# A change to a kernel

A Trainium2 kernel in raw Bass. Each change is traced through the code before it is run; then its result is given, and at the end why.

## The inputs

From the reference program:

~~~python
D_MODEL = 1024
BATCH = 1
SEQ = 1024
DEPTH = 1
CHUNK = 64
NORM_EPS = 1e-6
MIX_WIDTH = D_MODEL
POOL_WIDTH = MIX_WIDTH // 2
POOL_WINDOWS = (2, 4, 8, 16)
POOL_GROUPS = len(POOL_WINDOWS)
POOL_GROUP_DIM = POOL_WIDTH // POOL_GROUPS
GDN_HEAD_DIM = 128
GDN_WIDTH = MIX_WIDTH - POOL_WIDTH
GDN_HEADS = GDN_WIDTH // GDN_HEAD_DIM
CONV_WIDTH = 4
SPLIT_POINTS = (POOL_WIDTH, POOL_WIDTH + GDN_WIDTH, POOL_WIDTH + 2 * GDN_WIDTH, POOL_WIDTH + 3 * GDN_WIDTH, POOL_WIDTH + 4 * GDN_WIDTH, POOL_WIDTH + 4 * GDN_WIDTH + GDN_HEADS)
IN_PROJ_COLS = POOL_WIDTH + 4 * GDN_WIDTH + 2 * GDN_HEADS
PEER_HEADS = 8
PEER_N_KEYS = 128
PEER_N_EXPERTS = PEER_N_KEYS * PEER_N_KEYS
PEER_QUERY_DIM = 256
PEER_HALF = PEER_QUERY_DIM // 2
PEER_TOPK = 16
PEER_TOKEN_BLOCK = 128
kernel_name = "hybrid_pool_gdn_peer_block"
~~~

The reference program's inputs, by name, type and shape:

~~~text
x: float32 [1, 1024, 1024]
norm_mix_gain: float32 [1, 1024]
w_in: float32 [1, 1024, 2568]
conv_w: float32 [1, 4, 1536]
a_log: float32 [1, 4]
dt_bias: float32 [1, 4]
gdn_out_gain: float32 [1, 128]
w_pool: float32 [1, 4, 128, 128]
b_pool: float32 [1, 4, 128]
pool_scale: float32 [1, 512]
w_out: float32 [1, 1024, 1024]
norm_ffn_gain: float32 [1, 1024]
peer_w_query: float32 [1, 1024, 2048]
peer_sub_keys_1: float32 [1, 8, 128, 128]
peer_sub_keys_2: float32 [1, 8, 128, 128]
peer_expert_u: float32 [1, 16384, 1024]
peer_expert_v: float32 [1, 16384, 1024]
norm_final_gain: float32 [1024]
~~~

## The kernel

This version passes the check below. Parts that the changes do not touch are left out, as marked.

~~~python
from contextlib import ExitStack, contextmanager
import numpy as np
import concourse.bass as bass
from concourse import mybir
P = 128
SEQ, DM = 1024, 1024
TILES = SEQ // P
DB = DM // P
CHUNK = 64
HALF = 512
HEADS = 4
HD = 128
POOL_WINDOWS = (2, 4, 8, 16)
PAD = 16
TAPS = 4
EPS = 1e-6
PHEADS, NKEYS, TOPK = 8, 128, 16
QD = 2 * P
PICKS = PHEADS * TOPK
LEVELS = (2, 4, 8, 16, 32)
RING = 8
FRONT = 4
PASS = 2
UNITS = 16
Z_UNIT = UNITS
GROWTH = ([(0, u) for u in (*range(12), Z_UNIT, Z_UNIT + 1, Z_UNIT + 2, Z_UNIT + 3, *range(12, 16))] +
          [(1, u) for u in (*range(12), Z_UNIT, Z_UNIT + 1, *range(12, 16))])
GROWN = len(GROWTH)
PASS_FIRST = [GROWTH.index((0, 0)), GROWTH.index((1, 0)), GROWN]
FIRST_WINDOW = PHEADS - 3
ZW = 2 * P + 4
LOW = -3.0e38
WORK = 9888 - 1024
EXTRA = 3110
DIAGS = 8
class Chain:
    def __init__(self, engine, sem):
        self.engine, self.sem, self.base, self.n = engine, sem, 0, 0
    def mark(self, instruction):
        self.n += 1
        instruction.then_inc(self.sem, 1)
    def settle(self):
        self.engine.wait_ge(self.sem, self.base + self.n)
    def link(self, instruction):
        self.mark(instruction)
        self.settle()
    @contextmanager
    def loop(self, first, end, links):
        base, n = self.base, self.n
        with self.engine.Fori(first, end) as i:
            if links:
                self.base, self.n = i * links + (base + n - first * links), 0
            yield i
            assert self.n - (0 if links else n) == links, f"the body makes {self.n} links"
        self.base, self.n = base, n + (end - first) * links
class Cut:
    def __init__(self, ap):
        self.ap, self.at = ap, 0
    def __call__(self, cols):
        self.at += cols
        assert self.at <= self.ap.shape[1], (self.at, self.ap.shape)
        return self.ap[:, self.at - cols:self.at]
def constants():
    j, i = np.arange(P)[:, None], np.arange(P)[None, :]
    same = (j // CHUNK) == (i // CHUNK)
    level = np.where(j == i, len(LEVELS) + 2, 0)
    for n, s in enumerate((1,) + LEVELS):
        level = level + (n + 1) * ((j // (2 * s) == i // (2 * s)) & (j % (2 * s) < s) & (i % (2 * s) >= s))
    cols = [j == i, np.broadcast_to(np.arange(TOPK), (P, TOPK)), (j % CHUNK) == i[:, :CHUNK], np.ones((P, P)), level, same & (j <= i), same & (j > i)]
    for w in POOL_WINDOWS:
        cols.append(np.broadcast_to(1.0 / np.minimum(np.arange(PAD) + 1, w), (P, PAD)))
    return np.concatenate([c.astype(np.float32) for c in cols], axis=1)
N_KEPT = P + TOPK + CHUNK
N_MARKS = 2 * P
N_MASKS = 2 * P + len(POOL_WINDOWS) * PAD
def build(nc, a, out):
    F32, I32, U32 = mybir.dt.float32, mybir.dt.int32, mybir.dt.uint32
    ALU, ACT, AX = mybir.AluOpType, mybir.ActivationFunctionType, mybir.AxisListType
    PE, V, A, G = nc.tensor, nc.vector, nc.scalar, nc.gpsimd
    ds = bass.ds
    top = ExitStack()
    def sb(name, cols, dtype=F32):
        return top.enter_context(nc.sbuf_tensor(name, [P, cols], dtype))[:, :]
    def sem(name):
        return top.enter_context(nc.semaphore(name))
    def per_head(ap):
        return ap.rearrange("p (h c) -> p h c", h=HEADS)
    def over_heads(ap):
        return ap.unsqueeze(1).to_broadcast([P, HEADS, P])
    def over_cols(ap, cols=P):
        return ap.unsqueeze(2).to_broadcast([ap.shape[0], ap.shape[1], cols])
    with top:
        bank = [top.enter_context(nc.psum_tensor(f"bank{n}", [P, HALF], F32))[:, :] for n in range(8)]
        vc = Chain(V, sem("vector_chain"))
        kept = sb("kept", N_KEPT)
        ident, iota, pair_ident = kept[:, 0:P], kept[:, P:P + TOPK], kept[:, P + TOPK:]
        x_all = sb("x_all", TILES * DM)
        gain_cols = sb("gain_cols", 2 * DB)
        stat = sb("stat", 32)
        eps_col = sb("eps_col", 1)
        late = sb("late", 2 * 8 * DM)
        ring_mem = sb("ring_mem", RING * 2 * DM + EXTRA)
        work = sb("work", WORK)
        w_out = x_all
        w_score = late
        FS, PW = FRONT * P, PASS * P
        qkv_t = late[:, 0:12 * FS]
        z_all = ring_mem[:, 0:TILES * HALF]
        o_all = ring_mem[:, TILES * HALF:2 * TILES * HALF]
        hn_t = ring_mem[:, 2 * TILES * HALF:2 * TILES * HALF + DB * SEQ]
        TH = TILES * HEADS
        lasting = Cut(work)
        marks = lasting(N_MARKS)
        ones, level = marks[:, 0:P], marks[:, P:]
        log_dec, log_sum, beta, beta_dec, dec_end = (lasting(TH) for _ in range(5))
        out_gain = lasting(2)[:, 0:1]
        o_stat = [lasting(8) for _ in range(2)]
        ends = [lasting(4) for _ in range(2)]
        grow = Cut(ring_mem[:, RING * 2 * DM:])
        hn_now = grow(DB * PW)
        raw_now, sum_now, unit_now = (grow(PAD + PW) for _ in range(3))
        w_pool_now, history, small = grow(P), grow(62), grow(56)
        mix = Cut(work[:, lasting.at:])
        masks = mix(2 * P)
        causal, after = masks[:, 0:P], masks[:, P:2 * P]
        inv_count = late[:, 12 * SEQ - 2 * P:12 * SEQ - 2 * P + len(POOL_WINDOWS) * PAD]
        b_pool, pool_scale = small[:, 48:52], small[:, 52:56]
        per_head_in = mix(8)
        a_log, dt_bias = per_head_in[:, 0:4], per_head_in[:, 4:8]
        ab_all = mix(TILES * 8)
        pool_t = o_all[:, 0:4 * FS]
        def kept_history(u):
            if u < 12:
                return history[:, 3 * u:3 * u + 3]
            n = POOL_WINDOWS[u - 12] - 1
            return history[:, 36 + n - (u - 11):36 + n - (u - 11) + n]
        early = Cut(late[:, 0:12 * SEQ])
        wz, gain_mix, hn, junk = early(DB * 2 * ZW), early(DM), early(DM), early(DM)
        hn_tile = [early(DM) for _ in range(4)]
        wc = [late[:, 12 * SEQ + n * DM:12 * SEQ + (n + 1) * DM] for n in range(4)]
        wc_in = [sem(f"wc_in{n}") for n in range(4)]
        x_in = [sem(f"x_in{n}") for n in range(TILES - 2)]
        x_first_in, x_second_in, eps_set, const_in, wz_in, small_in, gains_in = (
            sem(n) for n in ("x_first_in", "x_second_in", "eps_set", "const_in", "wz_in", "small_in", "gains_in"))
        sq_made, ms_made, root_made, rstd_made = (sem(n) for n in ("sumsq_made", "mean_made", "root_made", "rstd_made"))
        hn_made, turned, tile_kept, z_made, z_kept, hn_kept = (
            sem(n) for n in ("hn_made", "hn_turned", "hn_tile_kept", "z_made", "z_kept", "hn_kept"))
        ORDER = (0, 4, 1, 5, 2, 6, 3, 7)
        PAIRS = TILES // 2
        def z_banks(p):
            return bank[(2, 6)[p % 2]], bank[(3, 7)[p % 2]], bank[4 + p % 2]
        with nc.Block() as block:
            @block.sync
            def _(sp):
                sp.dma_start(x_all[:, 0:DM], a["x"][0:P, :]).then_inc(x_first_in, 16)
                sp.dma_start(gain_mix, a["gain_mix"].partition_broadcast(P)).then_inc(const_in, 16)
                sp.dma_start(kept, a["constants"][:, 0:N_KEPT]).then_inc(const_in, 16)
                sp.dma_start(x_all[:, ORDER[1] * DM:(ORDER[1] + 1) * DM], a["x"][ORDER[1] * P:(ORDER[1] + 1) * P, :]).then_inc(x_second_in, 16)
                sp.dma_start(wz, a["wz"]).then_inc(wz_in, 16)
                for t in ORDER[2:]:
                    sp.dma_start(x_all[:, t * DM:(t + 1) * DM], a["x"][t * P:(t + 1) * P, :]).then_inc(x_in[ORDER.index(t) - 2], 16)
                sp.dma_start(marks, a["constants"][:, N_KEPT:N_KEPT + N_MARKS]).then_inc(small_in, 16)
                sp.dma_start(masks, a["constants"][:, N_KEPT + N_MARKS:N_KEPT + N_MARKS + 2 * P]).then_inc(small_in, 16)
                sp.dma_start(inv_count, a["constants"][:, N_KEPT + N_MARKS + 2 * P:]).then_inc(small_in, 16)
                sp.dma_start(small, a["per_channel"]).then_inc(small_in, 16)
                sp.dma_start(per_head_in, a["per_head"].partition_broadcast(P)).then_inc(small_in, 16)
                sp.dma_start(out_gain, a["out_gain"]).then_inc(small_in, 16)
                sp.dma_start(gain_cols, a["gain_cols"]).then_inc(gains_in, 16)
                for s in range(4):
                    sp.dma_start(wc[s], a["wc"][4 + s, :, :]).then_inc(wc_in[s], 16)
            @block.scalar
            def _(act):
                def root_mean(n):
                    if n > 1:
                        act.wait_ge(x_in[n - 2], 16)
                    A.activation(junk, x_all[:, ORDER[n] * DM:(ORDER[n] + 1) * DM], ACT.Square, accum_out=stat[:, n:n + 1]).then_inc(sq_made, 1)
                    act.wait_ge(ms_made, n + 1)
                    A.activation(stat[:, n + 16:n + 17], stat[:, n + 8:n + 9], ACT.Sqrt).then_inc(root_made, 1)
                def keep(n):
                    act.wait_ge(turned, n + 1)
                    if n > 3:
                        act.wait_ge(z_made, (n - 4) // 2 + 1)
                        act.wait_ge(hn_kept, n - 3)
                    A.activation(hn_tile[n % 4][:, 0:HALF], bank[0], ACT.Copy)
                    A.activation(hn_tile[n % 4][:, HALF:DM], bank[1], ACT.Copy).then_inc(tile_kept, 1)
                def keep_z(p):
                    act.wait_ge(z_made, p + 1)
                    first, second, other = z_banks(p)
                    t = ORDER[2 * p]
                    A.activation(z_all[:, t * HALF:t * HALF + 2 * P], first[:, 0:2 * P], ACT.Copy)
                    A.activation(ab_all[:, t * 8:t * 8 + 4], first[:, 2 * P:ZW], ACT.Copy)
                    A.activation(ab_all[:, t * 8 + 4:t * 8 + 8], second[:, 0:4], ACT.Copy)
                    A.activation(z_all[:, t * HALF + 2 * P:(t + 1) * HALF], second[:, 4:ZW], ACT.Copy)
                    t = ORDER[2 * p + 1]
                    if t >= FRONT + PASS:
                        A.activation(z_all[:, t * HALF + 2 * P:(t + 1) * HALF], other[:, 8:8 + 2 * P], ACT.Copy)
                    A.activation(ab_all[:, t * 8:t * 8 + 8], other[:, 0:8], ACT.Copy).then_inc(z_kept, 1)
                act.wait_ge(eps_set, 1)
                A.activation(stat[:, 31:32], eps_col, ACT.Sqrt)
                act.wait_ge(x_first_in, 16)
                root_mean(0)
                act.wait_ge(x_second_in, 16)
                root_mean(1)
                for n in range(TILES):
                    keep(n)
                    if n + 2 < TILES:
                        root_mean(n + 2)
                    if n > 2 and n % 2 == 1:
                        keep_z((n - 3) // 2)
                keep_z(PAIRS - 1)
            @block.vector
            def _(dve):
                def mean(n):
                    dve.wait_ge(sq_made, n + 1)
                    V.tensor_scalar(stat[:, n + 8:n + 9], stat[:, n:n + 1], 1.0 / DM, EPS, ALU.mult, ALU.add).then_inc(ms_made, 1)
                def scale(n):
                    dve.wait_ge(root_made, n + 1)
                    V.reciprocal(stat[:, n + 24:n + 25], stat[:, n + 16:n + 17]).then_inc(rstd_made, 1)
                def norm(n):
                    dve.wait_ge(rstd_made, n + 1)
                    if n > 0:
                        dve.wait_ge(turned, n)
                    V.scalar_tensor_tensor(hn, x_all[:, ORDER[n] * DM:(ORDER[n] + 1) * DM], stat[:, n + 24:n + 25],
                                           gain_mix, ALU.mult, ALU.mult).then_inc(hn_made, 1)
                V.memset(eps_col, EPS).then_inc(eps_set, 1)
                mean(0)
                scale(0)
                dve.wait_ge(const_in, 32)
                norm(0)
                mean(1)
                scale(1)
                for n in range(1, TILES):
                    norm(n)
                    if n + 1 < TILES:
                        mean(n + 1)
                        scale(n + 1)
            @block.tensor
            def _(pe):
                def turn(n):
                    pe.wait_ge(hn_made, n + 1)
                    if n > 0:
                        pe.wait_ge(tile_kept, n)
                    for d in range(DB):
                        m = PE.transpose(bank[d // 4][:, (d % 4) * P:(d % 4 + 1) * P], hn[:, d * P:(d + 1) * P], ident)
                    m.then_inc(turned, 1)
                def project_z(p, half):
                    if half == 0:
                        pe.wait_ge(tile_kept, 2 * p + 2)
                        if p > 1:
                            pe.wait_ge(z_kept, p - 1)
                    first, second, other = z_banks(p)
                    cols = slice(2 * P, 2 * P + 8) if ORDER[2 * p + 1] < FRONT + PASS else slice(2 * P, 2 * ZW)
                    n = cols.stop - cols.start
                    for d in range(half * 4, half * 4 + 4):
                        at = hn_tile[2 * p % 4][:, d * P:(d + 1) * P]
                        w = wz[:, 2 * d * ZW:2 * (d + 1) * ZW]
                        PE.matmul(first[:, 0:ZW], at, w[:, 0:ZW], start=(d == 0), stop=(d == DB - 1))
                        PE.matmul(second[:, 0:ZW], at, w[:, ZW:], start=(d == 0), stop=(d == DB - 1))
                        m = PE.matmul(other[:, 0:n], hn_tile[(2 * p + 1) % 4][:, d * P:(d + 1) * P], w[:, cols], start=(d == 0), stop=(d == DB - 1))
                    if half == 1:
                        m.then_inc(z_made, 1)
                pe.wait_ge(const_in, 32)
                turn(0)
                turn(1)
                turn(2)
                pe.wait_ge(wz_in, 16)
                for p in range(PAIRS):
                    project_z(p, 0)
                    if 2 * p + 3 < TILES:
                        turn(2 * p + 3)
                    project_z(p, 1)
                    if 2 * p + 4 < TILES:
                        turn(2 * p + 4)
            @block.gpsimd
            def _(pool):
                for n in range(TILES):
                    pool.wait_ge(tile_kept, n + 1)
                    G.tensor_copy(hn_t.rearrange("p (d s) -> p d s", d=DB)[:, :, ORDER[n] * P:(ORDER[n] + 1) * P],
                                  hn_tile[n % 4].rearrange("p (d s) -> p d s", d=DB)).then_inc(hn_kept, 1)
        spare, rest = Cut(late[:, 12 * FS:12 * SEQ]), Cut(work[:, lasting.at + mix.at:])
        square = [spare(FS)]
        raw = [spare(PAD + FS) for _ in range(2)]
        root = [spare(FS) for _ in range(2)]
        y = [spare(PAD + FS) for _ in range(2)]
        square.append(spare(FS))
        spare(192)
        diff = [spare(FS) for _ in range(2)]
        w_pool = spare(4 * P)
        front_tile = work[:, lasting.at + DM:lasting.at + DM + HALF]
        SOON = 14
        BEGUN = 4
        sp_a, sp_b, sp_c = (rest(TH) for _ in range(3))
        exp_sum = sp_a
        b_raw = ab_all.rearrange("p (t c) -> p t c", t=TILES)[:, :, 0:HEADS]
        a_raw = ab_all.rearrange("p (t c) -> p t c", t=TILES)[:, :, HEADS:2 * HEADS]
        def by_tile(ap):
            return ap.rearrange("p (t h) -> p t h", t=TILES)
        def over_tiles(ap):
            return ap.unsqueeze(1).to_broadcast([P, TILES, HEADS])
        w_out_in = sem("w_out_in")
        pool_w_in, proj_made, raw_kept, sums_made, silu_made, pooled, pool_kept, pads_made = (
            sem(n) for n in ("pool_w_in", "proj_made", "raw_kept", "sums_made", "silu_made", "pooled", "pool_kept", "pads_made"))
        kept_tiles = nc.dram_tensor("kept_tiles", (3, TILES, 2, P, 2 * P), F32).ap()
        z_tiles = nc.dram_tensor("z_tiles", (TILES, 2, P, 2 * P), F32).ap()
        pool_tiles = nc.dram_tensor("pool_tiles", (TILES, P, HALF), F32).ap()
        hn_tiles = nc.dram_tensor("hn_tiles", ((TILES - FRONT) // PASS, P, DB * PW), F32).ap()
        z_silu, z_stored, pool_stored, qkv_stored, hn_stored = (sem(n) for n in ("z_silu", "z_stored", "pool_stored", "qkv_stored", "hn_stored"))
        square_made, square_sum, norm_root, normed = (sem(n) for n in ("square_made", "square_sum", "norm_root", "qk_normed"))
        soft_in, soft_e, soft_l, dec_made, sums_done, exps_done = (
            sem(n) for n in ("softplus_in", "softplus_exp", "softplus_log", "log_decay_made", "decay_sums_made", "decay_exps_made"))
        with nc.Block() as block:
            @block.sync
            def _(sp):
                sp.dma_start(w_pool, a["w_pool"]).then_inc(pool_w_in, 16)
                for n in range((TILES - FRONT) // PASS):
                    first = FS + n * PW
                    sp.dma_start(hn_tiles[n, :, :].rearrange("p (d s) -> p d s", d=DB),
                                 hn_t.rearrange("p (d s) -> p d s", d=DB)[:, :, first:first + PW]).then_inc(hn_stored, 16)
                def store_kept(u):
                    if u < 8:
                        sp.wait_ge(normed, u + 1)
                    else:
                        sp.wait_ge(silu_made, u + 1)
                    b, h = u % 4 // 2, u % 2
                    sp.dma_start(kept_tiles[u // 4, 1:FRONT, b, :, h * P:(h + 1) * P].rearrange("t p k -> p t k"),
                                 qkv_t[:, u * FS + P:(u + 1) * FS].rearrange("p (t k) -> p t k", t=FRONT - 1)).then_inc(qkv_stored, 16)
                sp.dma_start(w_out, a["w_out"]).then_inc(w_out_in, 16)
                for u in range(4, UNITS):
                    sp.wait_ge(proj_made, u - 3)
                    sp.dma_start(wc[u % 4], a["wc"][(u + 4) % UNITS, :, :]).then_inc(wc_in[u % 4], 16)
                    if u in (8, 9, 10):
                        sp.wait_ge(z_silu, 3)
                        b, tiles = ((0, slice(0, FRONT)), (1, slice(0, FRONT)), (1, slice(FRONT + PASS, TILES)))[u - 8]
                        sp.dma_start(z_tiles[tiles, b, :, :].rearrange("t p k -> p t k"),
                                     z_all.rearrange("p (t k) -> p t k", t=TILES)[:, tiles, b * 2 * P:(b + 1) * 2 * P]).then_inc(z_stored, 16)
                    if u >= 8:
                        store_kept(u - 8)
                for u in range(8, 12):
                    store_kept(u)
                sp.wait_ge(z_stored, 16 * 3)
            @block.tensor
            def _(pe):
                def project(u):
                    pe.wait_ge(wc_in[u % 4], 16 * (u // 4 + 1))
                    if u > 3:
                        pe.wait_ge(raw_kept, u - 3)
                    for d in range(DB):
                        m = PE.matmul(bank[u % 4], wc[u % 4][:, d * P:(d + 1) * P], hn_t[:, d * SEQ:d * SEQ + FS],
                                      start=(d == 0), stop=(d == DB - 1))
                    m.then_inc(proj_made, 1)
                def second(u):
                    if u < 8:
                        pe.wait_ge(square_made, u + 1)
                        if u > 1:
                            pe.wait_ge(norm_root, u - 1)
                        PE.matmul(bank[4 + u % 2], ones, square[u % 2], start=True, stop=True).then_inc(square_sum, 1)
                    elif u >= 12:
                        g = u - 12
                        pe.wait_ge(pool_w_in, 16)
                        pe.wait_ge(sums_made, u + 1)
                        if g > 1:
                            pe.wait_ge(pool_kept, g - 1)
                        PE.matmul(bank[4 + g % 2], w_pool[:, g * P:(g + 1) * P], diff[g % 2], start=True, stop=True).then_inc(pooled, 1)
                project(0)
                project(1)
                pe.wait_ge(small_in, 96)
                pe.wait_ge(dec_made, 1)
                PE.matmul(bank[6][:, 0:TH], causal, log_dec, start=True, stop=True)
                PE.matmul(bank[6][:, TH:2 * TH], after, log_dec, start=True, stop=True).then_inc(sums_done, 1)
                for u in range(2, SOON):
                    project(u)
                    second(u - 2)
                pe.wait_ge(wc_in[SOON % 4], 16 * (SOON // 4 + 1))
                pe.wait_ge(raw_kept, SOON - 3)
                for d in range(BEGUN):
                    m = PE.matmul(bank[SOON % 4], wc[SOON % 4][:, d * P:(d + 1) * P], hn_t[:, d * SEQ:d * SEQ + FS],
                                  start=(d == 0), stop=(d == DB - 1))
                if BEGUN == DB:
                    m.then_inc(proj_made, 1)
                second(SOON - 2)
            @block.scalar
            def _(act):
                def keep_raw(u):
                    act.wait_ge(proj_made, u + 1)
                    if u > 1:
                        act.wait_ge(sums_made, u - 1)
                    old = kept_history(u)
                    A.activation(old, bank[u % 4][:, FS - old.shape[1]:], ACT.Copy)
                    A.activation(raw[u % 2][:, PAD:], bank[u % 4], ACT.Copy).then_inc(raw_kept, 1)
                def silu(u):
                    act.wait_ge(sums_made, u + 1)
                    at = qkv_t[:, u * FS:(u + 1) * FS]
                    A.activation(at, y[u % 2][:, PAD:], ACT.Silu).then_inc(silu_made, 1)
                    if u < 8:
                        act.wait_ge(silu_made, u + 1)
                        if u > 1:
                            act.wait_ge(square_sum, u - 1)
                        A.activation(square[u % 2], at, ACT.Square).then_inc(square_made, 1)
                def norm_sqrt(u):
                    act.wait_ge(square_sum, u + 1)
                    if u > 1:
                        act.wait_ge(normed, u - 1)
                    A.activation(root[u % 2], bank[4 + u % 2], ACT.Sqrt, bias=eps_col).then_inc(norm_root, 1)
                act.wait_ge(small_in, 96)
                A.activation(stat[:, 0:HEADS], a_log, ACT.Exp).then_inc(soft_e, 1)
                A.activation(by_tile(beta), b_raw, ACT.Exp, scale=-1.0).then_inc(soft_e, 1)
                act.wait_ge(soft_in, 1)
                A.activation(sp_b, sp_b, ACT.Exp).then_inc(soft_e, 1)
                act.wait_ge(soft_e, 3)
                A.activation(sp_c, sp_b, ACT.Ln, bias=1.0).then_inc(soft_l, 1)
                act.wait_ge(pads_made, 1)
                keep_raw(0)
                keep_raw(1)
                act.wait_ge(sums_done, 1)
                A.activation(exp_sum, bank[6][:, 0:TH], ACT.Exp)
                A.activation(dec_end, bank[6][:, TH:2 * TH], ACT.Exp).then_inc(exps_done, 1)
                silu(0)
                for u in range(2, SOON):
                    keep_raw(u)
                    if u - 1 < 12:
                        silu(u - 1)
                    if 2 <= u < 4:
                        part = z_all[:, (u - 2) * DM:(u - 1) * DM]
                        A.activation(part, part, ACT.Silu).then_inc(z_silu, 1)
                    if u == 4:
                        part = z_all.rearrange("p (t k) -> p t k", t=TILES)[:, FRONT + PASS:, 2 * P:]
                        A.activation(part, part, ACT.Silu).then_inc(z_silu, 1)
                    if u - 2 < 8:
                        norm_sqrt(u - 2)
            @block.vector
            def _(dve):
                def conv(u):
                    dve.wait_ge(raw_kept, u + 1)
                    if u > 1:
                        dve.wait_ge(silu_made, u - 1)
                    dst = y[u % 2][:, PAD:]
                    taps = [small[:, u * 4 + k:u * 4 + k + 1] for k in range(TAPS)]
                    vc.link(V.tensor_scalar(dst, raw[u % 2][:, PAD:], taps[TAPS - 1], None, ALU.mult))
                    for k in range(1, TAPS):
                        m = V.scalar_tensor_tensor(dst, raw[u % 2][:, PAD - k:PAD + FS - k], taps[TAPS - 1 - k], dst, ALU.mult, ALU.add)
                        if k < TAPS - 1:
                            vc.link(m)
                        else:
                            m.then_inc(sums_made, 1)
                def norm(u):
                    dve.wait_ge(norm_root, u + 1)
                    vc.link(V.reciprocal(root[u % 2], root[u % 2]))
                    at = qkv_t[:, u * FS:(u + 1) * FS]
                    V.tensor_tensor(at, at, root[u % 2], ALU.mult).then_inc(normed, 1)
                def pool_sums(g):
                    u, window = 12 + g, POOL_WINDOWS[g]
                    dve.wait_ge(raw_kept, u + 1)
                    if g == 0:
                        dve.wait_ge(silu_made, 12)
                    src, reach, n = raw[u % 2], 1, 0
                    while reach < window:
                        dst = y[n % 2]
                        vc.link(V.tensor_tensor(dst[:, PAD:], src[:, PAD:], src[:, PAD - reach:PAD + FS - reach], ALU.add))
                        src, reach, n = dst, 2 * reach, n + 1
                    if g > 1:
                        dve.wait_ge(pooled, g - 1)
                    vc.link(V.scalar_tensor_tensor(diff[g % 2], src[:, PAD:], 1.0 / window, raw[u % 2][:, PAD:], ALU.mult, ALU.subtract))
                    vc.link(V.tensor_tensor(diff[g % 2][:, 0:PAD], src[:, PAD:2 * PAD], inv_count[:, g * PAD:(g + 1) * PAD], ALU.mult))
                    V.tensor_tensor(diff[g % 2][:, 0:PAD], diff[g % 2][:, 0:PAD], raw[u % 2][:, PAD:2 * PAD], ALU.subtract).then_inc(sums_made, 1)
                    dve.wait_ge(sums_made, u + 1)
                def pool_out(g):
                    dve.wait_ge(pooled, g + 1)
                    V.tensor_scalar(front_tile[:, g * P:(g + 1) * P], bank[4 + g % 2][:, 0:P],
                                    b_pool[:, g:g + 1], pool_scale[:, g:g + 1], ALU.add, ALU.mult)
                    V.tensor_scalar(pool_t[:, g * FS + P:(g + 1) * FS], bank[4 + g % 2][:, P:],
                                    b_pool[:, g:g + 1], pool_scale[:, g:g + 1], ALU.add, ALU.mult).then_inc(pool_kept, 1)
                dve.wait_ge(small_in, 96)
                vc.link(V.tensor_tensor(by_tile(sp_a), a_raw, over_tiles(dt_bias), ALU.add))
                vc.link(V.tensor_scalar(sp_b, sp_a, -1.0, None, ALU.mult))
                V.tensor_tensor(sp_b, sp_b, sp_a, ALU.min).then_inc(soft_in, 1)
                dve.wait_ge(soft_e, 3)
                vc.link(V.tensor_scalar(beta, beta, 1.0, None, ALU.add))
                vc.link(V.reciprocal(beta, beta))
                dve.wait_ge(soft_l, 1)
                vc.link(V.scalar_tensor_tensor(sp_c, sp_a, 0.0, sp_c, ALU.max, ALU.add))
                V.scalar_tensor_tensor(by_tile(log_dec), by_tile(sp_c), -1.0, over_tiles(stat[:, 0:HEADS]), ALU.mult, ALU.mult).then_inc(dec_made, 1)
                dve.wait_ge(pads_made, 1)
                conv(0)
                dve.wait_ge(exps_done, 1)
                vc.link(V.tensor_copy(log_sum, bank[6][:, 0:TH]))
                vc.link(V.tensor_tensor(beta_dec, beta, exp_sum, ALU.mult))
                conv(1)
                for u in range(2, SOON):
                    if u < 12:
                        conv(u)
                    else:
# ... lines 492 to 496 left out
            def _(pool):
                for buf in (raw[0], raw[1], y[0]):
                    G.memset(buf[:, 0:PAD], 0.0)
                G.memset(y[1][:, 0:PAD], 0.0).then_inc(pads_made, 1)
        mixed_out, x_tile_in = sem("mixed_out"), sem("x_tile_in")
        cut = Cut(work[:, lasting.at:])
# ... lines 503 to 519 left out
        NL, Q_SCALE, W = len(LEVELS), HD ** -0.5, 2 * P
        class Places:
            def __init__(self, take, banks, stats):
                (self.dec, self.row, self.solve, self.scores, self.v_beta, self.k_beta, self.keys, self.q_dec,
                 self.inv_t) = (take(W) for _ in range(9))
                self.half = [b[:, n * W:(n + 1) * W] for b in banks for n in range(2)]
                self.sums, self.means, self.roots, self.rstds = (o_stat[stats][:, 2 * n:2 * n + 2] for n in range(4))
                self.ends = ends[stats]
# ... lines 528 to 536 left out
        def place(u):
            return places[1 if u == 1 else 0]
        def nth(u, i, each):
            return 2 * i + u + 1 if u < 2 else each * u + i + 1
        def pair(ap):
            return ap.rearrange("p (h c) -> p h c", h=2)
        def over_pair(ap):
            return ap.unsqueeze(1).to_broadcast([P, 2, P])
        def raw(u, kind):
            if u < 2:
                return raw_t[:, kind, 2 * u:2 * u + 2, 0:P]
            at = place(u)
            return pair((at.q_dec, at.inv_t, at.keys)[kind])
# ... lines 550 to 553 left out
        D = {n: sem("d_" + n) for n in names}
# ... lines 555 to 557 left out
        X = {n: sem("x_" + n) for n in names}
        names = ("hn_in", "weights_in", "w_pool_in", "projected", "history_read", "raw_kept", "summed", "silu_made", "square_made",
                 "second", "root_made", "done", "stored")
        U = {n: sem("u_" + n) for n in names}
# ... lines 562 to 564 left out
        B = {n: sem("b_" + n) for n in begin_names}
        key_product, w_score_kept, state_zero = sem("key_product"), sem("w_score_kept"), sem("state_zero")
        STEPS = 35
        FIRST_SLOT = (13, 45)
        WEIGHTS = 17 - BEGUN
        HALVES = 4 * PHEADS
        PROJECT = (75, 77, 80, 82)
        RESIDUAL, NEXT_SUM, NEXT_MEAN, NEXT_ROOT, QUERY, TURN, TURNED = 84, 85, 86, 87, 88, 89, 91
        FFN_GAIN, FIN_GAIN = 86, 8
        SCORES = TOPK - 3
        AHEAD = 2
        FRONT_HEADS = AHEAD + 1
        FRONT_HALVES = 4 * FRONT_HEADS
        FIRST_POOL = 26 - BEGUN
        FIRST_GAIN = 31
        LATE_SLOTS = (6, 8, 10, 12)
# ... lines 581 to 584 left out
        def deltas(q, n):
            return [(q - first, 2 * n + b) for b, first in enumerate(FIRST_SLOT) if 0 <= q - first < STEPS]
        def window(w):
            return w + FIRST_WINDOW
        def weights_place(w):
            return h_now if 1 <= window(w) % PHEADS <= 4 else idle_place
        def load_late(w):
            return window(w) % PHEADS == 5 or 12 <= GROWTH[w - 1][1] < Z_UNIT
        def squares(units):
            return sum(u < 8 for _, u in GROWTH[:units])
        def silus(units):
            return sum(u < 12 for _, u in GROWTH[:units])
        def seconds(units):
            return squares(units) + pools(units)
        def pools(units):
            return sum(12 <= u < Z_UNIT for _, u in GROWTH[:units])
        def sums(units):
            return sum(u < Z_UNIT for _, u in GROWTH[:units])
        def growth(w):
            return GROWTH[w] if 0 <= w < GROWN else (None, None)
        def turn_place(u):
            return place(u).half[4]
        def half_weight(n):
            j, s, part = n // 4, n // 2 % 2, n % 2
            return j, s, part, bank[(2, 7)[part] if n < 4 else (3, 7)[part] if n < FRONT_HALVES else 2]
        def query_buffer(n):
            return n if n < 2 * FRONT_HEADS else 2 * FRONT_HEADS + n % 2
        def loads_before(n):
            return 0 if n < 2 * FRONT_HEADS else (n - 2 * FRONT_HEADS) // 2
        def late_half(t, j, k):
            if t == 0 and k in LATE_SLOTS and j + FRONT_HEADS < PHEADS:
                return 4 * (j + FRONT_HEADS) + LATE_SLOTS.index(k)
            return None
        def mixed_bank(t, half):
            return bank[half] if t > 0 else bank[7 - 5 * half]
        with nc.Block() as block:
# ... lines 621 to 639 left out
                def load_x(t):
                    if t > 0:
                        sp.wait_ge(X["h_used"], t)
                        if t > 1:
                            sp.wait_ge(X["f_sumsq"], t - 1)
                        w = t * PHEADS - 4 - FIRST_WINDOW
                        if 0 <= w < GROWN:
                            sp.wait_ge(U["projected"], w + 1)
                    sp.dma_start(h_now, a["x"][t * P:(t + 1) * P, :]).then_inc(x_tile_in, 16)
                def load_pool(t):
                    if t >= FRONT:
                        sp.wait_ge(U["stored"], 16 * PASS_FIRST[(t - FRONT) // PASS + 1])
                    if t > 1:
                        sp.wait_ge(X["out_stored"], 16 * (t - 1))
                    sp.dma_start(hf_tile[t % 2][:, 0:HALF], pool_tiles[t, :, :]).then_inc(X["mixed_in"], 16)
                def store(t):
                    sp.wait_ge(X["out_made"], t + 1)
                    sp.dma_start(out[t * P:(t + 1) * P, :], hf_tile[t % 2]).then_inc(X["out_stored"], 16)
                def load_query(n):
                    at = query_buffer(n)
                    if loads_before(n) > 0:
                        sp.wait_ge(key_product, 2 * (n - 1))
                    sp.dma_start(w_query[at], a["w_query"][n, :, :]).then_inc(w_query_in[at], 16)
                def load_keys(u):
                    sp.wait_ge(D["uw_made"], u)
                    if u // 2 >= FRONT:
                        sp.wait_ge(U["stored"], 16 * (PASS_FIRST[(u // 2 - FRONT) // PASS] + 8))
                    sp.dma_start(place(u).inv_t, kept_tiles[1, u // 2, u % 2, :, :]).then_inc(D["k_in"], 16)
                def load_others(u):
                    sp.wait_ge(D["o_made"], u)
                    if u // 2 >= FRONT:
                        sp.wait_ge(U["stored"], 16 * (PASS_FIRST[(u // 2 - FRONT) // PASS] + 13))
                    sp.dma_start(place(u).q_dec, kept_tiles[0, u // 2, u % 2, :, :]).then_inc(D["qv_in"], 16)
                    sp.dma_start(place(u).keys, kept_tiles[2, u // 2, u % 2, :, :]).then_inc(D["qv_in"], 16)
                def load_z(u):
                    sp.wait_ge(D["ws_made"], nth(u, 1, 2))
                    n = (u // 2 - FRONT) // PASS
                    if n >= 0 and (n, Z_UNIT + u % 2 * 2) in GROWTH:
                        sp.wait_ge(U["stored"], 16 * (GROWTH.index((n, Z_UNIT + u % 2 * 2)) + 2))
                    sp.dma_start(place(u).k_beta, z_tiles[u // 2, u % 2, :, :]).then_inc(D["z_in"], 16)
# ... lines 680 to 729 left out
            def _(act):
# ... lines 731 to 764 left out
                def keep_weights(n):
                    j, s, part, at = half_weight(n)
                    if n == 0:
                        act.wait_ge(D["turned_kv"], 2)
                        act.wait_ge(D["queries_made"], 2)
                        act.wait_ge(qkv_stored, 16 * 12)
                        act.wait_ge(proj_made, UNITS)
                    act.wait_ge(key_product, n + 1)
                    to = w_score.rearrange("p (d k) -> p d k", d=DB)[:, 4 * part:4 * part + 4, j * QD + s * P:j * QD + (s + 1) * P]
                    A.activation(to, at.rearrange("p (d k) -> p d k", d=4), ACT.Copy).then_inc(w_score_kept, 1)
                def keep_pool(u, at):
                    act.wait_ge(proj_made, u + 1)
                    act.wait_ge(sums_made, u - 1)
                    old = kept_history(u)
                    A.activation(old, at[:, FS - old.shape[1]:], ACT.Copy)
                    A.activation(raw_front[u % 2][:, PAD:], at, ACT.Copy).then_inc(raw_kept, 1)
                def turned(t):
                    act.wait_ge(X["hf_turned"], t + 1)
                    A.activation(hf_t[:, 0:HALF], bank[0], ACT.Copy)
                    A.activation(hf_t[:, HALF:DM], bank[1], ACT.Copy).then_inc(X["hf_kept"], 1)
                def gate(n, j):
                    act.wait_ge(X["picked"], n + 1)
                    part = gates[:, ds(j * TOPK, TOPK)]
                    A.activation(part, part, ACT.Exp, accum_out=gate_sum[:, ds(j, 1)]).then_inc(X["gates_made"], 1)
                def cross(t):
                    act.wait_ge(X["used"], t * PICKS + (USED0 + PICKS))
                    for half in range(2):
                        cols = slice(half * HALF, (half + 1) * HALF)
                        A.activation(hf_tile[t % 2][low, cols], low_sum[half][high], ACT.Copy)
                        A.activation(hf_tile[t % 2][high, cols], high_sum[half][low], ACT.Copy).then_inc(X["crossed"], 1)
                def final_sum(t):
                    act.wait_ge(X["straight"], t + 1)
                    act.wait_ge(X["h_used"], min(t + 2, TILES))
                    A.activation(h_now, hf_tile[t % 2], ACT.Square, accum_out=f_stat[:, 0:1]).then_inc(X["f_sumsq"], 1)
                def final_root(t):
                    act.wait_ge(X["f_mean"], t + 1)
                    A.activation(f_stat[:, 2:3], f_stat[:, 1:2], ACT.Sqrt).then_inc(X["f_root"], 1)
                def next_sum(t):
                    act.wait_ge(X["h_made"], t + 1)
                    A.activation(hf_tile[t % 2], h_now, ACT.Square, accum_out=n_stat[:, 0:1]).then_inc(X["n_sumsq"], 1)
                def next_root(t):
                    act.wait_ge(X["n_mean"], t + 1)
                    A.activation(n_stat[:, 2:3], n_stat[:, 1:2], ACT.Sqrt).then_inc(X["n_root"], 1)
                def load_unit(w):
                    if w < GROWN:
                        tile, j = window(w) // PHEADS, window(w) % PHEADS
                        if j == 1:
                            act.wait_ge(X["h_used"], tile + 1)
                            if tile > 0:
                                act.wait_ge(X["f_sumsq"], tile)
                        if j == 5:
                            act.wait_ge(D["gated_turned"], 2 * tile + 4)
                            act.wait_ge(D["state_made"], nth(2 * tile + 3, 1, 2))
                        u = GROWTH[w][1]
                        act.dma_start(weights_place(w), a["wc"][(u + 4) % UNITS if u < Z_UNIT else u, :, :]).then_inc(U["weights_in"], 16)
# ... lines 820 to 880 left out
                def gated_identity(q):
                    j, k = q % PICKS // TOPK, q % TOPK
                    if k == 0:
                        act.wait_ge(X["gates_scaled"], q // TOPK + 1)
                    if q < (TILES - 1) * PICKS:
                        act.wait_ge(X["used"], USED0 + q + 1 - DIAGS)
                        A.activation(diag[k % DIAGS], pair_ident, ACT.Copy, scale=gates[:, ds(j * TOPK + k, 1)]).then_inc(X["weights_made"], 1)
                    else:
                        act.wait_ge(X["used"], USED0 + max(q + 1 - DIAGS // 2, (TILES - 1) * PICKS - DIAGS + 2 * (q % 4) + 2))
                        A.activation(whole_diag[k % (DIAGS // 2)], ident, ACT.Copy, scale=gates[:, ds(j * TOPK + k, 1)]).then_inc(X["weights_made"], 1)
                def pick(t, j, k):
                    n = t * PICKS + j * TOPK + (k + 1)
                    act.wait_ge(X["dot_made"], n)
                    A.activation(scored_gelu[:, k:k + 1], dots[:, k:k + 1], ACT.Gelu).then_inc(X["gelu_made"], 1)
                    act.wait_ge(X["gelu_made"], n)
                    act.wait_ge(X["weights_made"], n)
                    of = diag[k % DIAGS] if t < TILES - 1 else whole_diag[k % (DIAGS // 2)]
                    A.activation(of, of, ACT.Copy, scale=scored_gelu[:, k:k + 1]).then_inc(X["diag_made"], 1)
                    if n + 1 < TILES * PICKS:
                        gated_identity(n + 1)
                for s in range(STEPS):
                    delta(s, 0)
                    delta(s, 1)
                    if s == 8 - BEGUN:
                        keep_pool(14, bank[2])
                    if s == 16 - BEGUN:
                        keep_pool(15, bank[7])
                    if WEIGHTS <= s < WEIGHTS + 4:
# ... lines 909 to 961 left out
            def _(dve):
# ... lines 963 to 1036 left out
                def lower(n, u):
                    at = place(u)
                    V.scalar_tensor_tensor(pair(at.dec), over_pair(level), float(n + 2), pair(at.solve), ALU.is_equal, ALU.mult).then_inc(D["lower_made"], 1)
# ... lines 1040 to 1056 left out
                def pool_out(g, at):
                    dve.wait_ge(pooled, g + 1)
                    V.tensor_scalar(front_tile[:, g * P:(g + 1) * P], at[:, 0:P],
                                    b_pool[:, g:g + 1], pool_scale[:, g:g + 1], ALU.add, ALU.mult)
                    V.tensor_scalar(pool_t[:, g * FS + P:(g + 1) * FS], at[:, P:],
                                    b_pool[:, g:g + 1], pool_scale[:, g:g + 1], ALU.add, ALU.mult).then_inc(pool_kept, 1)
                def residual(t):
                    dve.wait_ge(x_tile_in, t * 16 + 16)
                    dve.wait_ge(mixed_out, t + 1)
                    for half in range(2):
                        h = h_now[:, half * HALF:(half + 1) * HALF]
                        m = V.tensor_tensor(h, mixed_bank(t, half), h, ALU.add)
                    m.then_inc(X["h_made"], 1)
                def next_mean(t):
                    dve.wait_ge(X["n_sumsq"], t + 1)
                    V.tensor_scalar(n_stat[:, 1:2], n_stat[:, 0:1], 1.0 / DM, EPS, ALU.mult, ALU.add).then_inc(X["n_mean"], 1)
                def query(t):
                    dve.wait_ge(X["n_root"], t + 1)
                    vc.link(V.reciprocal(n_stat[:, 3:4], n_stat[:, 2:3]))
                    dve.wait_ge(X["ffn_gain"], t + 1)
                    for half in range(2):
                        cols = slice(half * HALF, (half + 1) * HALF)
                        m = V.scalar_tensor_tensor(hf_tile[t % 2][:, cols], h_now[:, cols], n_stat[:, 3:4], bank[half], ALU.mult, ALU.mult)
                    m.then_inc(X["hf_made"], 1)
# ... lines 1081 to 1137 left out
                def gate(n, j):
                    dve.wait_ge(X["gates_made"], n + 1)
                    vc.link(V.reciprocal(gate_scale[:, ds(j, 1)], gate_sum[:, ds(j, 1)]))
                    part = gates[:, ds(j * TOPK, TOPK)]
                    V.tensor_scalar(part, part, gate_scale[:, ds(j, 1)], None, ALU.mult).then_inc(X["gates_scaled"], 1)
                def take_sum(t):
                    h = hf_tile[t % 2]
                    for half in range(2):
                        cols = slice(half * HALF, (half + 1) * HALF)
                        dve.wait_ge(X["crossed"], 2 * t + half + 1)
                        V.tensor_tensor(h[low, cols], low_sum[half][low], h[low, cols], ALU.add)
                        m = V.tensor_tensor(h[high, cols], high_sum[half][high], h[high, cols], ALU.add)
                    m.then_inc(X["straight"], 1)
                def final_mean(t):
                    dve.wait_ge(X["f_sumsq"], t + 1)
                    V.tensor_scalar(f_stat[:, 1:2], f_stat[:, 0:1], 1.0 / DM, EPS, ALU.mult, ALU.add).then_inc(X["f_mean"], 1)
# ... lines 1154 to 1222 left out
                for s in range(STEPS):
                    delta(s, 0)
                    delta(s, 1)
                    if s == 3:
                        pool_out(1, bank[7])
                    n = s + BEGUN
                    if 9 <= n < 15:
                        pool_step(2, n - 9)
# ... lines 1231 to 1289 left out
            def _(pe):
                def two(to, left, right):
                    for h in range(2):
                        c = slice(h * P, (h + 1) * P)
                        m = PE.matmul(to[:, c], left[:, c], right[:, c], start=True, stop=True)
                    return m
# ... lines 1296 to 1392 left out
                def gain(which):
                    for d in range(DB):
                        m = PE.matmul(bank[d // 4][:, (d % 4) * P:(d % 4 + 1) * P],
                                      gain_cols[:, which * DB + d:which * DB + d + 1].to_broadcast([P, P]), ident, start=True, stop=True)
                    return m
                def ffn_gain(t):
                    pe.wait_ge(X["h_made"], t + 1)
                    gain(0).then_inc(X["ffn_gain"], 1)
                def fin_gain(t):
                    pe.wait_ge(X["hf_kept"], min(t + 2, TILES))
                    if t > 0:
                        pe.wait_ge(X["out_made"], t)
                    gain(1).then_inc(X["fin_gain"], 1)
# ... lines 1406 to 1436 left out
                def turn(t):
                    pe.wait_ge(X["hf_made"], t + 1)
                    for d in range(DB):
                        m = PE.transpose(bank[d // 4][:, (d % 4) * P:(d % 4 + 1) * P], hf_tile[t % 2][:, d * P:(d + 1) * P], ident)
                    m.then_inc(X["hf_turned"], 1)
# ... lines 1442 to 1455 left out
                def pool_unit(u, d, at):
                    if d == 0 or u == 14:
                        pe.wait_ge(wc_in[u % 4], 16 * (u // 4 + 1))
                        pe.wait_ge(raw_kept, u - 1)
                        if u == 15:
                            pe.wait_ge(pool_kept, 2)
                    m = PE.matmul(at, wc[u % 4][:, d * P:(d + 1) * P], hn_t[:, d * SEQ:d * SEQ + FS], start=(d == 0), stop=(d == DB - 1))
                    if d == DB - 1:
                        m.then_inc(proj_made, 1)
                def pool_product(g, at):
                    pe.wait_ge(sums_made, 12 + g + 1)
                    pe.wait_ge(raw_kept, 12 + g + 1)
                    if g == 3:
                        pe.wait_ge(w_score_kept, 4)
                    PE.matmul(at, w_pool[:, g * P:(g + 1) * P], diff[g % 2], start=True, stop=True).then_inc(pooled, 1)
                def first_pool(step):
                    if step == 0:
                        pe.wait_ge(w_out_in, 16)
                        pe.wait_ge(pool_kept, 4)
                        pe.wait_ge(w_score_kept, 4)
                    half, d = step // 4, step % 4
                    PE.matmul(mixed_bank(0, half), hf_tile[0][:, d * P:(d + 1) * P],
                              w_out[:, d * DM + half * HALF:d * DM + (half + 1) * HALF], start=(d == 0), stop=False)
# ... lines 1479 to 1492 left out
                for s in range(STEPS):
                    delta(s, 0)
                    delta(s, 1)
                    if s == 1:
                        pool_product(1, bank[7])
                    if s < 16 - BEGUN:
                        n = s + BEGUN
                        pool_unit(14 + n // 8, n % 8, bank[(2, 7)[n // 8]])
                    if s == 15 - BEGUN:
                        pool_product(2, bank[2])
                    if s == 24 - BEGUN:
                        pool_product(3, bank[2])
                    if WEIGHTS <= s < WEIGHTS + 4:
# ... lines 1506 to 1596 left out
def kernel(x, norm_mix_gain, w_in, conv_w, a_log, dt_bias, gdn_out_gain, w_pool, b_pool, pool_scale, w_out,
# ... lines 1598 to 1605 left out
    ins = {n: nc.dram_tensor("in_" + n, v.shape, mybir.dt.from_np(v.dtype), kind="ExternalInput").ap() for n, v in data.items()}
    out = nc.dram_tensor("out", (SEQ, DM), mybir.dt.float32, kind="ExternalOutput").ap()
# ... lines 1608 to 1613 left out
    def rows(w):
        w = np.asarray(w)
        return w.reshape(-1, P, w.shape[1]).transpose(1, 0, 2).reshape(P, -1)
# ... lines 1617 to 1640 left out
~~~

## The check

Each version is built for the chip and then run in the instruction-level simulator with its race detector on. The run must end, and the outputs must be finite and agree with the reference within bounds. A version can fail by a data race, a semaphore race, a deadlock, NaN or inf, wrong values, a read of memory that it has not written, or a refusal by the build. The simulator fills memory that was never written with NaN and refuses most reads of bytes that still belong to an earlier tile. The race detector takes semaphore waits and drains, with what follows from them, as order. Queue order serves between TensorE's matmuls and transposes, except in the row-tile case below; on another engine it does not order a compute instruction's write after an earlier compute instruction's read, whatever the distance. It also counts as data races, when nothing orders them, two engines on one PSUM bank and 32-partition quadrant, reads included; two matmuls from different row tiles of one tiling mode into one bank and quadrant; and two Pool instructions in which different Q7 cores both read or both write the same 16 partitions, the cores being counted from each operand's start partition. A wait on an engine's compute instruction covers its earlier compute instructions. Most reads of SBUF or PSUM bytes last written under another tensor's name are refused, padding included.

## Change 1, to the kernel above

~~~diff
--- before.py
+++ after.py
@@ -288,7 +288,7 @@
         w_pool = spare(4 * P)
         front_tile = work[:, lasting.at + DM:lasting.at + DM + HALF]
         SOON = 14
-        BEGUN = 4
+        BEGUN = 0
         sp_a, sp_b, sp_c = (rest(TH) for _ in range(3))
         exp_sum = sp_a
         b_raw = ab_all.rearrange("p (t c) -> p t c", t=TILES)[:, :, 0:HEADS]
~~~

### Trace

1. The diff has one hunk: `BEGUN = 4` becomes `BEGUN = 0`. In the second block it sets the trip count of the unit-14 matmuls into `bank[2]`. In the third block it moves `WEIGHTS` 13→17, `FIRST_POOL` 22→26, the two `keep_pool` steps, the pool units and products, and the DVE index `n = s + BEGUN`. Banks 2 and 7, `proj_made`, `raw_kept`, `sums_made`, `pooled`, `pool_kept`, `key_product` and `w_score_kept` are involved. No shape changes.

2. Second block, PE tail. `pe.wait_ge(wc_in[SOON % 4], 64)` and `pe.wait_ge(raw_kept, 11)` remain; `for d in range(BEGUN)` runs zero times. Is `m` needed? Only under `if BEGUN == DB`, and 0 is not 8, so no increment is made. `second(12)` follows as before. Does the wait on `wc_in[2]` still get 64? SP loads u=14 after `proj_made` 11, and projects 0..13 supply 14, so it does.

3. Third block, `pool_unit`. The guard is now `s < 16` with `n = s`. At s=0: unit 14, d=0, `start=True` into bank 2. At s=7: d=7, `stop=True`, and `proj_made` reaches 15. At s=8: unit 15, d=0, bank 7. At s=15: d=7, `proj_made` reaches 16. All eight d of both units are covered exactly once; the first flag is on the first matmul. The Trainium skill (PSUM) says a matmul with the first flag clears the bank's bits and overwrites, so nothing stale in bank 2 is added.

4. Is bank 2 free at s=0? Its former reader is `keep_raw(10)`, whose copy gives `raw_kept` 11; unit 14 waits `raw_kept` ≥ 13. Closed. Are the weights there? `wc_in[2]` ≥ 64 is waited at every d of unit 14, and `wc_in[3]` ≥ 64 at d=0 of unit 15.

5. Bank 7: `pool_product(1, bank[7])` stays at s=1 and `pool_out(1, bank[7])` at DVE s=3. Unit 15 starts at s=8, later than the former s=4, and waits `pool_kept` ≥ 2. The reader is ordered before the new write.

6. ACT: `keep_pool(14, bank[2])` at s=8 needs `proj_made` 15, issued by PE at s=7. `keep_pool(15, bank[7])` at s=16 needs 16, issued at s=15. DVE runs `pool_step(2, n - 9)` at s=9..14, after `keep_pool(14)`. PE issues `pool_product(2, bank[2])` at s=15, waiting `raw_kept` 15 and `sums_made` 15. Does any engine wait for something behind its own waiter? The order 7→8→9..14→15 rises, so no cycle appears in these lines.

7. Weights: steps 17..20. `keep_weights(0)` waits `proj_made` 16 (s=15) before overwriting `late`, so hn_t and wc reads are finished. Are w_pool columns hit while `pool_product(3)` at s=24 still needs them? With j=0 the writes fall at d*2048..d*2048+256; w_pool lies at 11520..12032. d=5 covers 10240..10496 and diff starts at 10496; d=6 starts at 12288. No overlap.

8. Does weight part 0 in bank 2 collide with product 2 there, at s=15? The DVE reader of product 2 is in an unprinted line (partly left out `pool_step`, `weight_product`), so that wait cannot be quoted. The distance 15→17 equals the former 11→13. `pool_product(3)` waits `w_score_kept` ≥ 4, which closes bank 2 against the four weight reads.

9. `first_pool`: eight steps from 26 would end at s=33, inside `STEPS` = 35; formerly 22..29. Its step 0 waits `w_out_in`, `pool_kept` 4 and `w_score_kept` 4, so banks 7 and 2 are evacuated. Does the fixed `FIRST_GAIN = 31` now overlap it? Its use is left out; `gain` writes banks 0 and 1, while `mixed_bank(0, half)` is 7 and 2, so the printed targets are disjoint.

10. Could the delta steps collide with the moved work? Their banks are left out; all printed moved work keeps to banks 2 and 7 and its own waits, which depend on counts rather than on step numbers.

11. Weighing: totals of every moved semaphore are unchanged, and the rising order leaves no printed cycle. The riskiest access is the first unit-14 matmul, now in the third block, closed by `pe.wait_ge(raw_kept, u - 1)` and its start flag. What remains open is the unprinted use of `FIRST_GAIN` and the unprinted DVE steps. The forecast is a pass.

Verdict before the run: it passes the check (chance of passing: 86 in 100).

### Result

The version passed the check. It also gave the right result on a Trainium2 chip.

## Why change 1 passed

A near version deadlocked:

~~~text
DeadlockException: Deadlock detected!
simulate(): machine quiescent with 45 timeline(s) still parked — deadlock:
  core 0 I-1036: parked on SemWait { wait: SyncWait { sync_type: semaphore, id: 253, ant_name: Some("w_score_kept"), wait_mode: sem_ge_imm, wait_value: Some(12), wait_reg: None }, receive_overhead_ns: 8 }
  core 0 I-14328: parked on SemWait { wait: SyncWait { sync_type: semaphore, id: 166, ant_name: Some("d_turned_kv"), wait_mode: sem_ge_imm, wait_value: Some(1), wait_reg: None }, receive_overhead_ns: 7 }
[cut]
~~~

From that version to this one:

~~~diff
--- before.py
+++ after.py
@@ -289,5 +289,5 @@
         front_tile = work[:, lasting.at + DM:lasting.at + DM + HALF]
         SOON = 14
-        BEGUN = 8
+        BEGUN = 0
         sp_a, sp_b, sp_c = (rest(TH) for _ in range(3))
         exp_sum = sp_a
~~~

The point that decides between the two versions is the start of unit 15 on PE. `pool_unit` there runs `if u == 15: pe.wait_ge(pool_kept, 2)`, and the second count comes from `pool_out(1, bank[7])`, which needs `pooled` 2 from PE's own `pool_product(1, bank[7])` at `s == 1`. With `n = s + BEGUN`, unit 15 starts at n = 8. At `BEGUN = 0` that is s = 8, after the product, so PE has issued what it later waits on; the earlier kernel, at 4, reached it at s = 4. The wait also keeps the new bank-7 matmuls behind the old bank's reader.

The near version, at 8, starts unit 15 at s = 0. PE then waits for `pool_kept` 2 one step before it can issue `pool_product(1, ...)`, so the wait can never be met. The deciding rule, from the code, is that one engine's stream meets its waits in program order.

The message prints no `pool_kept` wait, being cut. Its parked waits on `w_score_kept` 12 and `d_turned_kv` 1 are likely followers of the stalled PE; the cycle itself follows from the printed lines. The pass on the chip is the stated result.

The trace in hindsight. The forecast was right. Step 5 decided it: product 1 at s=1, `pool_out` at s=3, unit 15 at s=8 behind `pool_kept` ≥ 2. Step 6 adds the rising order for product 2.

Step 8 is loose, though its conclusion holds, in "closes bank 2 against the four weight reads": `half_weight` gives `(2, 7)[part]` for n < 4, so two of the four reads are in bank 2 and two in bank 7; the wait for 4 covers all.

Step 11 named the first unit-14 matmul as riskiest, while the near version fails at unit 15's wait. Steps 8, 9 and 10 rested partly on left-out lines (`pool_step`, the use of `FIRST_GAIN`, delta). The result settles those doubts for this version under the check.

To carry over. When a constant shifts matmuls between steps of an in-order PE stream, check for each wait in the moved work, such as `pool_kept` here, that the PE instruction feeding it still comes earlier in that stream.
